# Transformer layer: dilated and latent attention, layer norms, convolutional gated feed-forward

A Trainium2 kernel in Tile, and a series of changes to it. Each change is traced through the code, then its result is given.

The kernel projects the input to queries, keys and values with hi/lo `F32R` splits, then runs eight dilated and eight latent-attention heads, and finishes with an output projection, two layer norms and a gated feed-forward. `attend` walks each head in blocks j = 3, 0, 2, 1. Per block, `turn` transposes probabilities through PSUM into `ph`/`pl`, `mix` multiplies them by the values, and `scores` prepares the next block. Between these pieces, credit from their estimated costs pays for steps of a `fill` generator that projects the operands of later heads. Tile orders the engines and gives slots, chiefly 36 `k4` slots, two each on `ph` and `pl`, and one PSUM slot on `M`.

## The inputs

The reference program's inputs, by name, type and shape:

~~~text
x: float32 [1, 1024, 1024]
w_in: float32 [1024, 1952]
g_cq: float32 [256]
g_ckv: float32 [128]
w_uq: float32 [256, 8, 96]
w_uk: float32 [128, 8, 64]
w_uv: float32 [128, 8, 64]
w_o: float32 [1024, 1024]
ln1_g: float32 [1024]
ln1_b: float32 [1024]
w_up: float32 [1024, 5632]
conv_w: float32 [3, 5632]
conv_b: float32 [5632]
w_down: float32 [2816, 1024]
ln2_g: float32 [1024]
ln2_b: float32 [1024]
~~~

## The kernel

This version passes the check below.

~~~python
import math
from contextlib import ExitStack
import numpy as np
import concourse.bass as bass
from concourse import mybir
F32 = mybir.dt.float32
I32 = mybir.dt.int32
F32R = mybir.dt.float32r
AF = mybir.ActivationFunctionType
ALU = mybir.AluOpType
S = 1024
DM = 1024
NT = S // 128
KT = DM // 128
FF = 2816
NF = FF // 128
HEADS = 8
ALPHA = 2.0 ** 0.25
LN_EPS = 1e-5
RMS_EPS = 1e-6
NEG = -1.0e30
def layer_kernel(tc, xT, xn, wqk, wv, wc, gc, wuq, wuk, wuv, wo, lnv, wup, cw, wdn,
                 ident_d, dtab_d, mask_d, cse_d, cso_d, krt_d, out):
    nc = tc.nc
    ctx = ExitStack()
    with ctx:
        ec = ctx.enter_context
        const = ec(tc.tile_pool(name="const", bufs=1))
        k4 = ec(tc.tile_pool(name="k4", bufs=36))
        rot = ec(tc.tile_pool(name="rot", bufs=2))
        small = ec(tc.tile_pool(name="small", bufs=5))
        ps = ec(tc.tile_pool(name="ps", bufs=1, space=bass.MemoryType.PSUM))
        dram = ec(tc.tile_pool(name="dram", bufs=1, space=bass.MemoryType.DRAM))
        def big(name, shape=(128, 1024), dt=F32):
            return k4.tile(list(shape), dt, tag="k4", name=name)
        def raw(name, shape=(128, 1024)):
            return rot.tile(list(shape), F32, tag="raw", bufs=2, name=name)
        def pt(name, shape=(128, 1024), dt=F32):
            return rot.tile(list(shape), dt, tag="P", bufs=4, name=name)
        def tt(name, shape=(128, 1024), dt=F32):
            return rot.tile(list(shape), dt, tag="T", bufs=2, name=name)
        def wt_tile(name, shape, dt=F32R):
            return rot.tile(list(shape), dt, tag="w", bufs=4, name=name)
        def half(name, tag, shape=(128, 512), dt=F32R):
            return rot.tile(list(shape), dt, tag=tag, bufs=2, name=name)
        def pS(name):
            return ps.tile([128, 1024], F32, tag="S", bufs=2, name=name)
        def pT(name):
            return ps.tile([128, 512], F32, tag="T", bufs=2, name=name)
        def pO(name):
            return ps.tile([128, 512], F32, tag="O", bufs=1, name=name)
        def pM(name):
            return ps.tile([128, 512], F32, tag="M", bufs=1, name=name)
        def split(hi, lo, src):
            nc.scalar.activation(hi, src, AF.Copy)
            nc.vector.tensor_tensor(lo, src, hi.bitcast(F32), op=ALU.subtract)
        def load_split(name, src, shape, alloc=wt_tile):
            r = raw(name + "_r", shape)
            nc.sync.dma_start(r, src)
            hi = alloc(name + "_h", shape, dt=F32R)
            lo = alloc(name + "_l", shape, dt=F32R)
            split(hi, lo, r)
            return hi, lo
        def mm3(acc, a, b, first, last):
            nc.tensor.matmul(acc, a[0], b[0], start=first, stop=False)
            nc.tensor.matmul(acc, a[0], b[1], start=False, stop=False)
            nc.tensor.matmul(acc, a[1], b[0], start=False, stop=last)
        def rsqrt(eng, out, v, n, eps):
            x = small.tile([128, n], F32, tag="rx", bufs=2, name="rx")
            y = small.tile([128, n], F32, tag="ry", bufs=2, name="ry")
            t = small.tile([128, n], F32, tag="rt", bufs=2, name="rt")
            nc.vector.tensor_scalar(x, v, eps, None, op0=ALU.add)
            yi = y.bitcast(I32)
            nc.vector.tensor_scalar(yi, x.bitcast(I32), 1, None, op0=ALU.logical_shift_right)
            nc.vector.tensor_scalar(yi, yi, -1.0, float(0x5F3759DF), op0=ALU.mult, op1=ALU.add)
            for i in range(3):
                eng.tensor_tensor(t, y, y, op=ALU.mult)
                eng.tensor_tensor(t, t, x, op=ALU.mult)
                eng.tensor_scalar(t, t, -0.5, 1.5, op0=ALU.mult, op1=ALU.add)
                eng.tensor_tensor(out if i == 2 else y, y, t, op=ALU.mult)
        ident = const.tile([128, 128], F32, name="ident")
        nc.sync.dma_start(ident, ident_d)
        ones = const.tile([128, 128], F32, name="ones")
        nc.gpsimd.memset(ones, 1.0)
        gcs = const.tile([128, 3], F32, name="gcs")
        nc.sync.dma_start(gcs, gc)
        cws = const.tile([128, 2 * NF, 4], F32, name="cws")
        nc.sync.dma_start(cws, cw)
        oT = [dram.tile([8, 128, 256], F32, name=f"oT{j}") for j in range(4)]
        x1d = [dram.tile([128, DM], F32, name=f"x1d{t}") for t in range(NT)]
        class Head:
            def __init__(self, pair, par, ops, table, scale, vt):
                self.pair, self.par, self.ops, self.table, self.scale, self.vt = pair, par, ops, table, scale, vt
                self.P, self.T, self.acc = {}, {}, {}
            def scores(self, qb):
                W = (qb + 1) * 128
                sc = pS("sc")
                n = 1 if W <= 512 else 2
                w = W // n
                ops = self.ops()
                for i, (Q, K) in enumerate(ops):
                    for c in range(n):
                        nc.tensor.matmul(sc[:, c * 512:c * 512 + w], Q[:, qb * 128:qb * 128 + 128],
                                         K[:, c * w:c * w + w], start=(i == 0), stop=(i == len(ops) - 1))
                scv = sc.rearrange("p (a b) -> p a b", a=2)[:, :n, :w]
                tv = self.table()[:, 1024 - W:1024].rearrange("p (a b) -> p a b", a=n)
                m = small.tile([128, 1], F32, tag="m", name="m")
                nc.vector.tensor_tensor_reduce(out=scv, in0=scv, in1=tv, scale=self.scale(qb), scalar=3.0e38,
                                               op0=ALU.add, op1=ALU.min, accum_out=m)
                p = pt("p")
                den = small.tile([128, 1], F32, tag="den", name="den")
                nc.scalar.activation(p[:, :W].rearrange("p (a b) -> p a b", a=n), scv, AF.Exp,
                                     bias=m, scale=-1.0, accum_out=den)
                rden = small.tile([128, 1], F32, tag="rden", name="rden")
                nc.vector.reciprocal(rden, den)
                nc.gpsimd.tensor_scalar(p[:, :W], p[:, :W], rden, 1.0, op0=ALU.mult, op1=ALU.mult)
                self.P[qb] = p
                return len(ops) * n * max(0.107, w / 2370.0)
            def turn(self, j, b):
                T = pT("T")
                n, plan = 0, []
                for kb in (2 * b, 2 * b + 1):
                    qs = [q for q in (2 * j, 2 * j + 1) if q >= kb]
                    plan.append((kb, n, 128 * len(qs)))
                    for q in qs:
                        nc.tensor.transpose(T[:, n:n + 128], self.P[q][:, kb * 128:kb * 128 + 128], ident)
                        n += 128
                ph, pl = half("ph", "ph"), half("pl", "pl")
                split(ph[:, :n], pl[:, :n], T[:, :n])
                self.T[j, b] = ph, pl, plan
                return n / 1170.0
            def mix(self, j, b):
                if b == 0:
                    self.acc[j] = pO("acc")
                acc = self.acc[j]
                ph, pl, plan = self.T.pop((j, b))
                cost = 0.0
                for kb, o, w in plan:
                    dst = acc[:, 256 - w:256]
                    nc.tensor.matmul(dst, self.vt(kb), ph[:, o:o + w], start=(kb == 0), stop=False)
                    nc.tensor.matmul(dst, self.vt(kb), pl[:, o:o + w], start=False, stop=(kb == 2 * j + 1))
                    cost += 0.216
                if b == j:
                    bot = small.tile([64, 256], F32, tag="bot", bufs=2, name="bot")
                    nc.scalar.activation(bot, acc[64:128, :256], AF.Copy)
                    o = small.tile([128, 256], F32, tag="o", bufs=2, name="o")
                    r = slice(64 * self.par, 64 * self.par + 64)
                    nc.vector.tensor_tensor(o[r], acc[0:64, :256], bot, op=ALU.add)
                    nc.sync.dma_start(oT[j][self.pair, r, :], o[r])
                return cost
        ORDER = (3, 0, 2, 1)
        def pieces(j):
            t = [("turn", b) for b in range(j + 1)]
            x = [("mix", b) for b in range(j + 1)]
            q = [("scores", 0), ("scores", 1)]
            if j == 0:
                return [t[0], q[0], q[1], x[0]]
            r = [t[0], q[0], t[1], x[0], q[1]]
            for b in range(2, j + 1):
                r += [t[b], x[b - 1]]
            return r + [x[j]]
        def run(gen):
            for _ in gen:
                pass
        def chain(*gens):
            for g in gens:
                yield from g
        def attend(heads, fill_of):
            stream = [(i, j) for i in range(len(heads)) for j in ORDER]
            for q in (0, 1):
                heads[0].scores(2 * stream[0][1] + q)
            credit = 0.0
            for k, (i, j) in enumerate(stream):
                h = heads[i]
                if j == ORDER[0]:
                    fill, share, whole = fill_of(i)
                nxt = stream[k + 1] if k + 1 < len(stream) else None
                if nxt and nxt[0] != i and whole:
                    run(fill)
                for what, b in pieces(j):
                    if what == "scores":
                        if nxt is None:
                            continue
                        credit += share * heads[nxt[0]].scores(2 * nxt[1] + b)
                    elif what == "turn":
                        credit += share * h.turn(j, b)
                    else:
                        credit += share * h.mix(j, b)
                    while credit > 0:
                        c = next(fill, None)
                        if c is None:
                            credit = 0.0
                        else:
                            credit -= c
        dq = {}
        def evac_qk(pair, which, g, acc):
            c = slice(g * 512, g * 512 + 512)
            for par in range(2):
                key = (2 * pair + par, which)
                if key not in dq:
                    dq[key] = big(f"d{which}", (128, 1024), F32R)
                t = dq[key]
                a = slice(64 * par, 64 * par + 64)
                b = slice(64 - 64 * par, 128 - 64 * par)
                nc.scalar.activation(t[a, c], acc[a, :], AF.Copy)
                nc.vector.tensor_tensor(t[b, c], acc[a, :], t[a, c].bitcast(F32), op=ALU.subtract)
        def swap_q(head):
            t = dq[(head, 0)]
            u = big("dqs", (128, 1024), F32R)
            nc.gpsimd.dma_start(u[0:64, :], t[64:128, :])
            nc.gpsimd.dma_start(u[64:128, :], t[0:64, :])
            dq[(head, 2)] = u
        xh, xl = [], []
        def load_x(kt):
            r = raw("x_r")
            nc.sync.dma_start(r, xT[kt * 128:kt * 128 + 128, :])
            h, l = big("xh", dt=F32R), big("xl", dt=F32R)
            split(h, l, r)
            xh.append(h)
            xl.append(l)
        def x3(kt, s):
            return xh[kt][:, s], xl[kt][:, s]
        def load_slab(i):
            return load_split("wqk", wqk[i], (128, KT, 128))
        def w3(wt, kt):
            return wt[0][:, kt, :], wt[1][:, kt, :]
        def in_qk(pair, pacc):
            for which in range(2):
                wt = load_slab(2 * pair + which)
                for g in range(2):
                    acc = pacc("acc_qk")
                    for kt in range(KT):
                        mm3(acc, w3(wt, kt), x3(kt, slice(g * 512, g * 512 + 512)), kt == 0, kt == KT - 1)
                        if kt % 2:
                            yield 1.3
                    evac_qk(pair, which, g, acc)
                if which == 0:
                    for par in range(2):
                        swap_q(2 * pair + par)
        def evac_v(vts, t, acc):
            for pr in range(4):
                a = acc[:, pr * 128:pr * 128 + 128].rearrange("p (h e) -> p h e", h=2)
                o = vts[pr][t // 4][:, t % 4]
                nc.scalar.activation(o[:, :, 0:64], a, AF.Copy)
                nc.vector.tensor_tensor(o[:, :, 64:128], a, o[:, :, 0:64].bitcast(F32), op=ALU.subtract)
        def v_tiles(name):
            return [[big(name, (128, 4, 2, 128), F32R) for _ in range(2)] for _ in range(4)]
        def all_banks(name):
            s0, s1, t0, t1, o, m = pS(name), pS(name), pT(name), pT(name), pO(name), pM(name)
            return [s0[:, :512], s0[:, 512:], s1[:, :512], s1[:, 512:], t0, t1, o, m]
        vd = v_tiles("vd")
        accs = all_banks("acc_v")
        for kt in range(KT):
            if kt % 2 == 0:
                wt = load_split("wv", wv[kt // 2], (128, 2, 512))
            load_x(kt)
            for t in range(NT):
                mm3(accs[t], x3(kt, slice(t * 128, t * 128 + 128)), w3(wt, kt % 2), kt == 0, kt == KT - 1)
        for t in range(NT):
            evac_v(vd, t, accs[t])
        run(in_qk(0, pT))
        cT = {}
        KE, KO = {}, {}
        rs = const.tile([128, 16], F32, name="rs")
        rq = const.tile([128, 8], F32, name="rq")
        def in_c():
            ms = const.tile([128, 3, 8], F32, name="ms")
            for b in range(2):
                cT[b] = (big("cTh", dt=F32R), big("cTl", dt=F32R))
            ckf = big("ckf")
            for i in range(4):
                wt = load_split("wc", wc[i], (128, KT, 128))
                if i == 3:
                    krt = big("krt")
                    nc.sync.dma_start(krt, krt_d)
                    for k in range(2):
                        KE[k] = big("KE", dt=F32R)
                        KO[k] = big("KO", dt=F32R)
                for g in range(2):
                    s = slice(g * 512, g * 512 + 512)
                    acc = pM("acc_c")
                    for kt in range(KT):
                        mm3(acc, w3(wt, kt), x3(kt, s), kt == 0, kt == KT - 1)
                        if kt % 2:
                            yield 1.3
                    if i == 3:
                        t0 = half("t0", "ph", (64, 512), F32)
                        t1 = half("t1", "pl", (64, 512), F32)
                        nc.vector.tensor_tensor(t0, acc[0:64, :], krt[0:64, s], op=ALU.mult)
                        nc.vector.tensor_tensor(t1, acc[64:128, :], krt[64:128, s], op=ALU.mult)
                        nc.vector.tensor_tensor(t0, t0, t1, op=ALU.add)
                        split(KO[0][0:64, s], KO[1][0:64, s], t0)
                        nc.scalar.activation(KE[0][64:128, s], t0, AF.Copy)
                        nc.vector.tensor_tensor(KE[1][64:128, s], t0, KO[0][0:64, s].bitcast(F32),
                                                op=ALU.subtract)
                        continue
                    sq = half("sq", "ph", (128, 512), F32)
                    nc.scalar.activation(sq, acc, AF.Square)
                    gs = gcs[:, i:i + 1]
                    if i < 2:
                        h, l = cT[i]
                        nc.scalar.activation(h[:, s], acc, AF.Copy, scale=gs)
                        nc.vector.scalar_tensor_tensor(l[:, s], acc, gs, h[:, s].bitcast(F32),
                                                       op0=ALU.mult, op1=ALU.subtract)
                    else:
                        nc.scalar.activation(ckf[:, s], acc, AF.Copy, scale=gs)
                    T = pT("Tms")
                    for q in range(4):
                        nc.tensor.matmul(T[:, q:q + 1], sq[:, q * 128:q * 128 + 128], ones[:, 0:1],
                                         start=True, stop=True)
                    nc.vector.tensor_copy(ms[:, i, 4 * g:4 * g + 4], T[:, 0:4])
                if i == 2:
                    mv = small.tile([128, 16], F32, tag="mvc", bufs=1, name="mvc")
                    nc.vector.tensor_tensor(mv[:, 0:8], ms[:, 0, :], ms[:, 1, :], op=ALU.add)
                    nc.vector.tensor_scalar(mv[:, 0:8], mv[:, 0:8], 1.0 / 256.0, None, op0=ALU.mult)
                    nc.vector.tensor_scalar(mv[:, 8:16], ms[:, 2, :], 1.0 / 128.0, None, op0=ALU.mult)
                    rsqrt(nc.vector, rs, mv, 16, RMS_EPS)
                    nc.vector.tensor_scalar(rq, rs[:, 0:8], -1.0 / math.sqrt(96.0), None, op0=ALU.mult)
                    yield 1.3
            cT[2] = (big("ckh", dt=F32R), big("ckl", dt=F32R))
            for g in range(2):
                s = slice(g * 512, g * 512 + 512)
                dg = half("dg", "ph", (128, 4, 128), F32)
                T = pT("Tbc")
                for q in range(4):
                    nc.gpsimd.tensor_scalar(dg[:, q, :], ident, rs[:, 8 + 4 * g + q:9 + 4 * g + q], 1.0,
                                            op0=ALU.mult, op1=ALU.mult)
                    nc.tensor.matmul(T[:, q * 128:q * 128 + 128], ones, dg[:, q, :], start=True, stop=True)
                nc.vector.tensor_tensor(ckf[:, s], ckf[:, s], T, op=ALU.mult)
                split(cT[2][0][:, s], cT[2][1][:, s], ckf[:, s])
                yield 1.3
        L = {}
        def mla_prepare():
            L["mask"] = big("mask")
            nc.sync.dma_start(L["mask"], mask_d)
            for i, d in enumerate((cse_d, cso_d)):
                L["cs", i] = big("cs")
                nc.sync.dma_start(L["cs", i], d)
            L["uq"] = [load_split("uq", wuq[i], (128, 1024), big) for i in range(2)]
            uv = load_split("uv", wuv, (128, 512), big)
            L["uk"] = load_split("uk", wuk, (128, 512), big)
            ckv = cT[2]
            L["v"] = v_tiles("vm")
            for t in range(NT):
                acc = pM("acc_vm")
                s = slice(t * 128, t * 128 + 128)
                mm3(acc, (ckv[0][:, s], ckv[1][:, s]), (uv[0], uv[1]), True, True)
                evac_v(L["v"], t, acc)
                yield 0.65
        def mla_qk(h):
            uk, uq, ckv = L["uk"], L["uq"], cT[2]
            c = slice((h // 2) * 128, (h // 2) * 128 + 128)
            for g in range(2):
                s = slice(g * 512, g * 512 + 512)
                acc = pM("acc_k")
                mm3(acc, (uk[0][:, c], uk[1][:, c]), (ckv[0][:, s], ckv[1][:, s]), True, True)
                K, r = (KO, slice(64, 128)) if h % 2 else (KE, slice(0, 64))
                split(K[0][r, s], K[1][r, s], acc[r, :])
                yield 0.65
            c = slice(h * 128, h * 128 + 128)
            qh, ql = big("qh", dt=F32R), big("ql", dt=F32R)
            L["q", h] = qh, ql
            qf = tt("qf")
            for g in range(2):
                s = slice(g * 512, g * 512 + 512)
                acc = pM("acc_q")
                for b in range(2):
                    mm3(acc, (uq[b][0][:, c], uq[b][1][:, c]), (cT[b][0][:, s], cT[b][1][:, s]), b == 0, b == 1)
                nc.vector.tensor_tensor(qf[:, s], acc, L["cs", h % 2][:, s], op=ALU.mult)
                nc.scalar.activation(qh[:, s], qf[:, s], AF.Copy)
                nc.gpsimd.tensor_tensor(ql[:, s], qf[:, s], qh[:, s].bitcast(F32), op=ALU.subtract)
                yield 1.3
        tabs = {}
        def load_tab(h):
            tabs[h] = tt("tab")
            nc.sync.dma_start(tabs[h], dtab_d[h])
        def dil_head(h):
            return Head(4 + h // 2, h % 2,
                        lambda: [(dq[h, 0], dq[h, 1]), (dq[h, 2], dq[h, 1])], lambda: tabs[h],
                        lambda qb: -0.125, lambda kb: vd[h // 2][kb // 4][:, kb % 4, h % 2, :])
        def mla_head(h):
            K = KO if h % 2 else KE
            return Head(h // 2, h % 2,
                        lambda: [(L["q", h][0], K[0]), (L["q", h][0], K[1]), (L["q", h][1], K[0])],
                        lambda: L["mask"], lambda qb: rq[:, qb:qb + 1],
                        lambda kb: L["v"][h // 2][kb // 4][:, kb % 4, h % 2, :])
        wos = []
        def load_wo(n):
            while n and len(wos) < 8:
                wos.append(load_split("wo", wo[len(wos)], (128, 1024), big))
                n -= 1
        lead = chain(in_qk(1, pM), in_qk(2, pM), in_qk(3, pM), in_c(), mla_prepare(), mla_qk(0))
        def fill_of(i):
            if i < 8:
                if i + 1 < 8:
                    load_tab(i + 1)
                return lead, 1.2, i == 7
            h = i - 8
            if h >= 6:
                load_wo(3)
            if h == 7:
                return iter(()), 0.0, False
            return mla_qk(h + 1), 0.4, True
        load_tab(0)
        attend([dil_head(h) for h in range(8)] + [mla_head(h) for h in range(8)], fill_of)
        load_wo(8)
        def load_ln(i):
            r = []
            for k in range(2):
                t = big("lnv")
                nc.sync.dma_start(t, lnv[2 * i + k:2 * i + k + 1, :].to_broadcast([128, DM]))
                r.append(t)
            return r
        ln1 = load_ln(0)
        def layer_norm(hx, gb):
            st = small.tile([128, 2, 6], F32, tag="st", name="st")
            for c in range(2):
                nc.vector.bn_stats(st[:, c, :], hx[:, c * 512:c * 512 + 512])
            mv = small.tile([128, 2], F32, tag="mv", name="mv")
            nc.vector.bn_aggr(mv, st)
            rs = small.tile([128, 1], F32, tag="rs1", name="rs1")
            rsqrt(nc.vector, rs, mv[:, 1:2], 1, LN_EPS)
            nc.vector.tensor_scalar(hx, hx, mv[:, 0:1], rs, op0=ALU.subtract, op1=ALU.mult)
            nc.vector.tensor_tensor(hx, hx, gb[0], op=ALU.mult)
            nc.vector.tensor_tensor(hx, hx, gb[1], op=ALU.add)
        x1T = [[(big("x1h", (128, 2, 512), F32R), big("x1l", (128, 2, 512), F32R)) for _ in range(4)]
               for _ in range(2)]
        for t in range(NT):
            ot = raw("ot", (128, 8, 128))
            nc.sync.dma_start(ot, oT[t // 2][:, :, (t % 2) * 128:(t % 2) * 128 + 128].rearrange("r p t -> p r t"))
            oh, ol = wt_tile("oh", (128, 8, 128)), wt_tile("ol", (128, 8, 128))
            split(oh, ol, ot)
            xr = tt("xr")
            nc.sync.dma_start(xr, xn[t * 128:t * 128 + 128, :])
            acc = pS("acc_o")
            for pr in range(8):
                for c in range(2):
                    s = slice(c * 512, c * 512 + 512)
                    mm3(acc[:, s], (oh[:, pr, :], ol[:, pr, :]), (wos[pr][0][:, s], wos[pr][1][:, s]),
                        pr == 0, pr == 7)
            hx = pt("hx")
            for c in range(2):
                s = slice(c * 512, c * 512 + 512)
                nc.vector.scalar_tensor_tensor(hx[:, s], xr[:, s], ALPHA, acc[:, s], op0=ALU.mult, op1=ALU.add)
            layer_norm(hx, ln1)
            nc.sync.dma_start(x1d[t], hx)
            g, tq = t // 4, t % 4
            for c in range(2):
                T = pT("Tx")
                for i in range(4):
                    nc.tensor.transpose(T[:, i * 128:i * 128 + 128],
                                        hx[:, (4 * c + i) * 128:(4 * c + i) * 128 + 128], ident)
                for kp in range(2):
                    h, l = x1T[g][2 * c + kp]
                    src = T[:, kp * 256:kp * 256 + 256].rearrange("p (a b) -> p a b", a=2)
                    split(h[:, :, tq * 128:tq * 128 + 128], l[:, :, tq * 128:tq * 128 + 128], src)
        act = []
        def up(i):
            wt = load_split("wup", wup[i], (128, KT, 128))
            acc = pS("acc_u")
            for g in range(2):
                for kt in range(KT):
                    h, l = x1T[g][kt // 2]
                    mm3(acc[:, g * 512:g * 512 + 512], w3(wt, kt), (h[:, kt % 2, :], l[:, kt % 2, :]),
                        kt == 0, kt == KT - 1)
            y = pt("y")
            nc.scalar.activation(y, acc, AF.Identity, scale=cws[:, i, 2:3], bias=cws[:, i, 3:4])
            nc.vector.scalar_tensor_tensor(y[:, 1:], acc[:, :S - 1], cws[:, i, 1:2], y[:, 1:],
                                           op0=ALU.mult, op1=ALU.add)
            nc.vector.scalar_tensor_tensor(y[:, 2:], acc[:, :S - 2], cws[:, i, 0:1], y[:, 2:],
                                           op0=ALU.mult, op1=ALU.add)
            return y
        for f in range(NF):
            ya = up(2 * f)
            yg = up(2 * f + 1)
            nc.scalar.activation(yg, yg, AF.Gelu_apprx_tanh)
            a = big("act") if f < 20 else tt("act")
            nc.vector.tensor_tensor(a, ya, yg, op=ALU.mult)
            act.append(a)
        ln2 = load_ln(1)
        TAIL = 4
        def residual(t, acc):
            xr = pt("x1r")
            nc.sync.dma_start(xr, x1d[t])
            hx = big("h2")
            for c in range(2):
                s = slice(c * 512, c * 512 + 512)
                nc.vector.scalar_tensor_tensor(hx[:, s], xr[:, s], ALPHA, acc[c], op0=ALU.mult, op1=ALU.add)
            return hx
        def finish(t, hx):
            layer_norm(hx, ln2)
            nc.sync.dma_start(out[t * 128:t * 128 + 128, :], hx)
        pending = []
        for g in range(2):
            banks = all_banks("acc_d")
            accs = [banks[2 * i:2 * i + 2] for i in range(4)]
            def down(f, tq, wt, ah, al):
                s = slice(tq * 128, tq * 128 + 128)
                for c in range(2):
                    d = slice(c * 512, c * 512 + 512)
                    mm3(accs[tq][c], (ah[:, s], al[:, s]), (wt[0][:, d], wt[1][:, d]), f == 0, f == NF - 1)
            held = []
            for f in range(NF):
                tail = g == 1 and f >= NF - TAIL
                wt = load_split("wdn", wdn[f], (128, 1024), big if tail else wt_tile)
                if tail:
                    hl = big("ahl", (128, 2, 512), F32R)
                    ah, al = hl[:, 0, :], hl[:, 1, :]
                else:
                    ah, al = half("ah", "ph"), half("al", "pl")
                split(ah, al, act[f][:, g * 512:g * 512 + 512])
                if tail:
                    held.append((f, wt, ah, al))
                else:
                    for tq in range(4):
                        down(f, tq, wt, ah, al)
                if g == 1 and f % 4 == 2 and pending:
                    finish(*pending.pop(0))
            for tq in range(4):
                for f, wt, ah, al in held:
                    down(f, tq, wt, ah, al)
                hx = residual(4 * g + tq, accs[tq])
                if g == 0:
                    pending.append((tq, hx))
                else:
                    finish(4 + tq, hx)
def _constants():
    f = np.float32
    ident = np.eye(128, dtype=f)
    d = (np.arange(128)[:, None] + 896 - np.arange(1024)[None, :]).astype(np.float64)
    c = (((d >= 0) & (d <= 128)).astype(np.float64) + ((d >= 0) & (d <= 512) & (d % 4 == 0))
         + ((d >= 0) & (d % 16 == 0)))
    lnc = np.log(np.where(c > 0, c, 1.0))
    dtab = np.stack([np.where(c > 0, 8.0 * (lnc - 2.0 ** -(h + 1) * d), NEG) for h in range(8)]).astype(f)
    mask = np.where(d >= 0, 0.0, NEG).astype(f)
    freqs = (10000.0 ** (-(np.arange(16) / 16.0))).astype(f)
    ang = (np.arange(S, dtype=f)[:, None] * freqs[None, :]).astype(np.float64)
    cos, sin = np.cos(ang).astype(f), np.sin(ang).astype(f)
    n = np.concatenate([cos, cos, -sin, sin], axis=1)
    krt = np.concatenate([cos.T] * 4 + [-sin.T, sin.T] * 2, axis=0)
    one = np.ones((64, S), f)
    cse = np.concatenate([one, n.T], axis=0)
    cso = np.concatenate([n.T, one], axis=0)
    return ident, dtab, mask, np.ascontiguousarray(cse), np.ascontiguousarray(cso), krt
def _lay_out(x, w_in, g_cq, g_ckv, w_uq, w_uk, w_uv, w_o, ln1_g, ln1_b, w_up, conv_w, conv_b, w_down,
             ln2_g, ln2_b):
    A = lambda a: np.ascontiguousarray(np.asarray(a))
    x, w_in, w_uq = A(x)[0], A(w_in), A(w_uq)
    def slab(w):
        return w.reshape(KT, 128, w.shape[1]).transpose(1, 0, 2)
    qk = []
    for pr in range(4):
        for b in (416, 928):
            qk.append(slab(w_in[:, b + 128 * pr:b + 128 * pr + 128]))
    wv = w_in[:, 1440:1952].reshape(4, 2, 128, 512).transpose(0, 2, 1, 3)
    kr, ks = w_in[:, 384:416], np.concatenate([w_in[:, 400:416], w_in[:, 384:400]], axis=1)
    wc = np.stack([slab(w) for w in (w_in[:, :128], w_in[:, 128:256], w_in[:, 256:384],
                                     np.concatenate([kr, kr, ks, ks], axis=1))])
    gc = np.concatenate([A(g_cq), A(g_ckv)]).reshape(3, 128).T
    uq = []
    for h in range(8):
        w = w_uq[:, h]
        rope = np.concatenate([w[:, 64:96], w[:, 80:96], w[:, 64:80]], axis=1)
        uq.append(np.concatenate([w[:, :64], rope] if h % 2 == 0 else [rope, w[:, :64]], axis=1))
    wuq = np.concatenate(uq, axis=1).reshape(2, 128, 1024)
    lnv = np.stack([A(ln1_g), A(ln1_b), A(ln2_g), A(ln2_b)])
    w_up = A(w_up)
    wup, cwl = [], []
    cwb = np.concatenate([A(conv_w), A(conv_b)[None]], axis=0)
    for f in range(NF):
        for b in (0, FF):
            c = slice(b + 128 * f, b + 128 * f + 128)
            wup.append(slab(w_up[:, c]))
            cwl.append(cwb[:, c].T)
    cw = np.stack(cwl, axis=1)
    ident, dtab, mask, cse, cso, krt = _constants()
    return [x.T, x, np.stack(qk), wv, wc, gc, wuq, A(w_uk).reshape(128, 512), A(w_uv).reshape(128, 512),
            A(w_o).reshape(8, 128, 1024), lnv, np.stack(wup), cw, A(w_down).reshape(NF, 128, 1024),
            ident, dtab, mask, cse, cso, krt]
_NAMES = ["xT", "xn", "wqk", "wv", "wc", "gc", "wuq", "wuk", "wuv", "wo", "lnv", "wup", "cw", "wdn",
          "ident", "dtab", "mask", "cse", "cso", "krt"]
def kernel(**inputs):
    import concourse.bacc as _bacc
    import concourse.tile as _tile
    from concourse.bass_utils import run_bass_kernel_spmd as _run
    nc = _bacc.Bacc("TRN2", target_bir_lowering=False, num_devices=1)
    arrays, args = {}, []
    for name, a in zip(_NAMES, _lay_out(**inputs)):
        a = np.ascontiguousarray(a)
        arrays[f"in_{name}"] = a
        args.append(nc.dram_tensor(f"in_{name}", a.shape, mybir.dt.from_np(a.dtype), kind="ExternalInput").ap())
    args.append(nc.dram_tensor("out_0", (1, S, DM), F32, kind="ExternalOutput").ap())
    with _tile.TileContext(nc) as tc:
        layer_kernel(tc, *args[:-1], args[-1].rearrange("b s d -> (b s) d"))
    r = _run(nc, [arrays], core_ids=[0])
    return r.results[0]["out_0"]
~~~

## The check

Each version is built for the chip and then run in the instruction-level simulator with its race detector on. The run must end, and the outputs must be finite and agree with the reference within bounds. A version can fail by a data race (a PSUM bank conflict among them), a semaphore race, a deadlock, NaN or inf, wrong values, a read of memory that it has not written, or a refusal by the build. The simulator fills memory that was never written with NaN and refuses most reads of bytes that still belong to an earlier tile. Tile gives a tile its slot at its first write; tiles of one tag take their slots in the order in which the code first writes them, while other ready work may be reordered; a deadlock over slots is found when the kernel is built.

## Change 1, to the kernel above

~~~diff
--- before.py
+++ after.py
@@ -1,4 +1,5 @@
 import math
+from itertools import islice
 from contextlib import ExitStack
 import numpy as np
 import concourse.bass as bass
@@ -41,6 +42,8 @@
             return rot.tile(list(shape), dt, tag="T", bufs=2, name=name)
         def wt_tile(name, shape, dt=F32R):
             return rot.tile(list(shape), dt, tag="w", bufs=4, name=name)
+        def quart(name, tag, shape=(128, 256)):
+            return small.tile(list(shape), F32, tag=tag, bufs=2, name=name)
         def half(name, tag, shape=(128, 512), dt=F32R):
             return rot.tile(list(shape), dt, tag=tag, bufs=2, name=name)
         def pS(name):
@@ -141,9 +144,9 @@
                     nc.tensor.matmul(dst, self.vt(kb), pl[:, o:o + w], start=False, stop=(kb == 2 * j + 1))
                     cost += 0.216
                 if b == j:
-                    bot = small.tile([64, 256], F32, tag="bot", bufs=2, name="bot")
+                    bot = quart("bot", "bot", (64, 256))
                     nc.scalar.activation(bot, acc[64:128, :256], AF.Copy)
-                    o = small.tile([128, 256], F32, tag="o", bufs=2, name="o")
+                    o = quart("o", "o")
                     r = slice(64 * self.par, 64 * self.par + 64)
                     nc.vector.tensor_tensor(o[r], acc[0:64, :256], bot, op=ALU.add)
                     nc.sync.dma_start(oT[j][self.pair, r, :], o[r])
@@ -175,7 +178,8 @@
                 if j == ORDER[0]:
                     fill, share, whole = fill_of(i)
                 nxt = stream[k + 1] if k + 1 < len(stream) else None
-                if nxt and nxt[0] != i and whole:
+                ahead = stream[k + 2] if k + 2 < len(stream) else None
+                if ahead and ahead[0] != i and whole:
                     run(fill)
                 for what, b in pieces(j):
                     if what == "scores":
@@ -284,18 +288,21 @@
                         if kt % 2:
                             yield 1.3
                     if i == 3:
-                        t0 = half("t0", "ph", (64, 512), F32)
-                        t1 = half("t1", "pl", (64, 512), F32)
-                        nc.vector.tensor_tensor(t0, acc[0:64, :], krt[0:64, s], op=ALU.mult)
-                        nc.vector.tensor_tensor(t1, acc[64:128, :], krt[64:128, s], op=ALU.mult)
-                        nc.vector.tensor_tensor(t0, t0, t1, op=ALU.add)
-                        split(KO[0][0:64, s], KO[1][0:64, s], t0)
-                        nc.scalar.activation(KE[0][64:128, s], t0, AF.Copy)
-                        nc.vector.tensor_tensor(KE[1][64:128, s], t0, KO[0][0:64, s].bitcast(F32),
-                                                op=ALU.subtract)
+                        for c in range(2):
+                            u = slice(g * 512 + c * 256, g * 512 + c * 256 + 256)
+                            a = acc[:, c * 256:c * 256 + 256]
+                            t0, t1 = quart("t0", "o"), quart("t1", "bot", (64, 256))
+                            nc.vector.tensor_tensor(t0[0:64], a[0:64], krt[0:64, u], op=ALU.mult)
+                            nc.vector.tensor_tensor(t1, a[64:128], krt[64:128, u], op=ALU.mult)
+                            nc.vector.tensor_tensor(t1, t0[0:64], t1, op=ALU.add)
+                            split(KO[0][0:64, u], KO[1][0:64, u], t1)
+                            nc.scalar.activation(KE[0][64:128, u], t1, AF.Copy)
+                            nc.vector.tensor_tensor(KE[1][64:128, u], t1, KO[0][0:64, u].bitcast(F32),
+                                                    op=ALU.subtract)
                         continue
-                    sq = half("sq", "ph", (128, 512), F32)
-                    nc.scalar.activation(sq, acc, AF.Square)
+                    sqs = [quart("sq", "o") for _ in range(2)]
+                    for c in range(2):
+                        nc.scalar.activation(sqs[c], acc[:, c * 256:c * 256 + 256], AF.Square)
                     gs = gcs[:, i:i + 1]
                     if i < 2:
                         h, l = cT[i]
@@ -306,7 +313,7 @@
                         nc.scalar.activation(ckf[:, s], acc, AF.Copy, scale=gs)
                     T = pT("Tms")
                     for q in range(4):
-                        nc.tensor.matmul(T[:, q:q + 1], sq[:, q * 128:q * 128 + 128], ones[:, 0:1],
+                        nc.tensor.matmul(T[:, q:q + 1], sqs[q // 2][:, (q % 2) * 128:(q % 2) * 128 + 128], ones[:, 0:1],
                                          start=True, stop=True)
                     nc.vector.tensor_copy(ms[:, i, 4 * g:4 * g + 4], T[:, 0:4])
                 if i == 2:
@@ -320,12 +327,12 @@
             cT[2] = (big("ckh", dt=F32R), big("ckl", dt=F32R))
             for g in range(2):
                 s = slice(g * 512, g * 512 + 512)
-                dg = half("dg", "ph", (128, 4, 128), F32)
                 T = pT("Tbc")
                 for q in range(4):
-                    nc.gpsimd.tensor_scalar(dg[:, q, :], ident, rs[:, 8 + 4 * g + q:9 + 4 * g + q], 1.0,
+                    dg = quart("dg", "o", (128, 128))
+                    nc.gpsimd.tensor_scalar(dg, ident, rs[:, 8 + 4 * g + q:9 + 4 * g + q], 1.0,
                                             op0=ALU.mult, op1=ALU.mult)
-                    nc.tensor.matmul(T[:, q * 128:q * 128 + 128], ones, dg[:, q, :], start=True, stop=True)
+                    nc.tensor.matmul(T[:, q * 128:q * 128 + 128], ones, dg, start=True, stop=True)
                 nc.vector.tensor_tensor(ckf[:, s], ckf[:, s], T, op=ALU.mult)
                 split(cT[2][0][:, s], cT[2][1][:, s], ckf[:, s])
                 yield 1.3
@@ -389,12 +396,14 @@
             while n and len(wos) < 8:
                 wos.append(load_split("wo", wo[len(wos)], (128, 1024), big))
                 n -= 1
-        lead = chain(in_qk(1, pM), in_qk(2, pM), in_qk(3, pM), in_c(), mla_prepare(), mla_qk(0))
+        cgen = in_c()
+        lead = [(in_qk(1, pM), 1.05), (in_qk(2, pM), 1.05), (chain(in_qk(3, pM), islice(cgen, 16)), 2.0),
+                (chain(cgen, mla_prepare(), mla_qk(0)), 1.7)]
         def fill_of(i):
             if i < 8:
                 if i + 1 < 8:
                     load_tab(i + 1)
-                return lead, 1.2, i == 7
+                return lead[i // 2] + (i % 2 == 1,)
             h = i - 8
             if h >= 6:
                 load_wo(3)
@@ -402,7 +411,8 @@
                 return iter(()), 0.0, False
             return mla_qk(h + 1), 0.4, True
         load_tab(0)
-        attend([dil_head(h) for h in range(8)] + [mla_head(h) for h in range(8)], fill_of)
+        with tc.manual_schedule(engines={mybir.EngineType.PE}):
+            attend([dil_head(h) for h in range(8)] + [mla_head(h) for h in range(8)], fill_of)
         load_wo(8)
         def load_ln(i):
             r = []
~~~

The attention loop is placed under `tc.manual_schedule` for PE, `lead` becomes four per-pair fills drained one block earlier, and `in_c`'s `sq`, `t0`, `t1` and `dg` move to `quart` tiles. Two things are to be checked: whether every `k4` slot a fill's evacuation needs is released by PE work earlier in code order, and whether the two-slot `o` and `bot` tags serve `in_c` and `mix` without a circular wait.

`vd` takes 8 `k4` slots, `xh` and `xl` 16, each pair's `dq` tiles 6, so pairs 0 and 1 make 36. Each fill is emptied within its two heads. The second starts after pair 0's 6 `dq` and 2 `vd` tiles are released and reaches 34. The third starts at 26 and adds 6 for pair 3 and 4 for `cT`: 36. The fourth starts at 28 and adds `ckf`, `krt`, four `KE`/`KO` and two `cT[2]`: 36. The `x` tiles, `ckf` and `krt` then go, leaving 18. `mla_prepare` adds 19, but its last four come past 27.3 of credit, a head giving 1.7 × 12.253 = 20.8, so head 6's three are free, and `mla_qk(0)`'s two reach at most 36. Every release comes from earlier code.

On tag `o`, the two `sq` are read by the four matmuls into `T`, each `dg` by its own matmul, `t0` by VectorE, `o` by its DMA. On `bot`, VectorE and ScalarE read. Each last reader precedes the next claimant of its slot, so no later `mix` is needed.

Verdict: it passes the check.

Result: the version passed the check.

## Change 2, to the kernel above

~~~diff
--- before.py
+++ after.py
@@ -1,4 +1,5 @@
 import math
+from itertools import islice
 from contextlib import ExitStack
 import numpy as np
 import concourse.bass as bass
@@ -175,7 +176,8 @@
                 if j == ORDER[0]:
                     fill, share, whole = fill_of(i)
                 nxt = stream[k + 1] if k + 1 < len(stream) else None
-                if nxt and nxt[0] != i and whole:
+                ahead = stream[k + 2] if k + 2 < len(stream) else None
+                if ahead and ahead[0] != i and whole:
                     run(fill)
                 for what, b in pieces(j):
                     if what == "scores":
@@ -402,7 +404,8 @@
                 return iter(()), 0.0, False
             return mla_qk(h + 1), 0.4, True
         load_tab(0)
-        attend([dil_head(h) for h in range(8)] + [mla_head(h) for h in range(8)], fill_of)
+        with tc.manual_schedule(engines={mybir.EngineType.PE}):
+            attend([dil_head(h) for h in range(8)] + [mla_head(h) for h in range(8)], fill_of)
         load_wo(8)
         def load_ln(i):
             r = []
~~~

The `attend` call is placed under `tc.manual_schedule` for PE, and the draining of `fill` is tested against `stream[k + 2]` instead of `stream[k + 1]`. Two things are to be checked: whether each `ph` slot that `sq` or `dg` needs is released by PE work earlier in code order, and whether the `k4` slots for `lead`'s `dq` tiles are released before the PE instructions that depend on them.

`sq` comes from `half("sq", "ph", (128, 512), F32)`, and `ph` has 2 slots. `turn` takes one and only `mix` releases it; `pieces` puts `turn` b before `mix` b-1, so both are held between them. The `sq` for `i` = 1, `g` = 1 is emitted at step 65 of `lead`, once credit passes 64 × 1.3 = 83.2. Five heads give 5 × 1.2 × 12.253 = 73.52. In head 5, block j = 2, the sum is 82.89 before `turn` 2 and 83.29 after it.

So `sq` needs a slot while `turn` 1 and `turn` 2 hold both. `mix` 1 would free one, but PE keeps code order and must first run the matmul into `T[:, q:q + 1]`, which reads the unwritten `sq`. The circle is closed.

The `dq` slots hold. Pair 2's tiles start in head 1's last block, after its last `scores`. Pair 3's first four use five slots from head 2 and `vd[0]`, and its last two follow head 3's last `scores`.

Verdict: it deadlocks.

Result: the version deadlocked.

~~~text
DeadlockException: Deadlock detected!
Tile sq_2584 (needed by I-2585, InstActivation from kernel.py::300) is waiting for a slot of tag 'ph' of pool 'rot' (bufs=2); all of that tag's slots are held by ph_2550, ph_2580.
Tile uv_r_3235 (needed by I-3236, InstDMACopy from kernel.py::60) is waiting for a slot of tag 'raw' of pool 'rot' (bufs=2); all of that tag's slots are held by uq_r_3223, uq_r_3229.
If the tiles on a line above must be live at the same time, raise bufs= for their tag or give some of them another tag.
  line 596, in kernel: with _tile.TileContext(nc) as tc:
~~~

## Change 3, on top of change 1

~~~diff
--- before.py
+++ after.py
@@ -178,8 +178,7 @@
                 if j == ORDER[0]:
                     fill, share, whole = fill_of(i)
                 nxt = stream[k + 1] if k + 1 < len(stream) else None
-                ahead = stream[k + 2] if k + 2 < len(stream) else None
-                if ahead and ahead[0] != i and whole:
+                if nxt and nxt[0] != i and whole:
                     run(fill)
                 for what, b in pieces(j):
                     if what == "scores":
~~~

The drain of `fill` is again decided by `stream[k + 1]`, so a `whole` fill is run out before a head's last block rather than its last two. Two things are to be checked: whether the next head's `dq` or `L["q", h]` operands are written before its first `scores`, and whether the `k4` slots needed by the later-drained fill are released by PE work earlier in code order.

`run(fill)` stands before the `pieces(j)` loop, and the next head's first `scores` are issued in that loop during a head's last block, j = 1. There `nxt[0] != i`, so a `whole` fill is emitted completely first. Heads 1, 3 and 5 finish the next pair's `dq`, head 7 finishes `mla_qk(0)`, and heads 8 to 14 finish `L["q", h]` for the next. Heads 0, 2, 4 and 6 are followed by a head of their own pair, whose `dq` exist.

Steps move only later within the same two heads, so `k4` can be counted at pair boundaries. Pairs 0 and 1 make 8 + 16 + 12 = 36. The second fill starts at 28 and ends at 34. The third starts at 26 and adds 6 `dq` and 4 `cT`: 36. The fourth starts at 28 and adds 8: 36. With the `x` tiles, `ckf` and `krt` gone, 18 remain. The 19 of `mla_prepare` end in head 7, after head 6's three are released, and `mla_qk(0)`'s two reach at most 36. Every release comes from earlier code.

Verdict: it passes the check.

Result: the version passed the check.

## Change 4, to the kernel above

~~~diff
--- before.py
+++ after.py
@@ -394,7 +394,7 @@
             if i < 8:
                 if i + 1 < 8:
                     load_tab(i + 1)
-                return lead, 1.2, i == 7
+                return lead, 1.45, i == 7
             h = i - 8
             if h >= 6:
                 load_wo(3)
~~~

The share of attention cost credited to `lead` during the first eight heads rises from 1.2 to 1.45. Two things are to be checked: whether the `k4` slots that `in_qk`, `in_c` and `mla_prepare` need at their new positions can be released without waiting on those fills, and whether `sq` and `dg` on tag `ph` can be written and released without blocking the `turn` tiles that follow them.

At step 45 of `lead`, past 57.2 of credit, pair 3's second `d1` is wanted. Written so far are 8 `vd`, 16 `xh`/`xl` and 24 `dq`, less pair 0's 6, head 2's 3 and 2 `vd`: 37 for 36 slots. Three heads give 3 × 1.45 × 12.253 = 53.3, so this is head 3's first block, while its `dq` are last read by `scores` in its third. PE may reorder ready work here. Those `scores` have their operands and use tags on which no fill tile waits, so they run and free three slots. In head 6, `mla_prepare`'s 19 tiles and `mla_qk(0)`'s two meet 18 free slots, and head 6's `scores` free three.

The first `sq` stands at step 53, in head 3's last block, after those `scores`. It is released by four matmuls into `T`, and `dg` by its four `ones` matmuls; neither needs a later `turn`. Where `turn` tiles hold both `ph` slots, their `mix` has `ph`, `pl` and `vt` written and may pass the matmul that waits for `sq`.

Verdict: it passes the check.

Result: the version passed the check.

## Change 5, on top of change 4

~~~diff
--- before.py
+++ after.py
@@ -1,4 +1,5 @@
 import math
+from itertools import islice
 from contextlib import ExitStack
 import numpy as np
 import concourse.bass as bass
@@ -402,7 +403,8 @@
                 return iter(()), 0.0, False
             return mla_qk(h + 1), 0.4, True
         load_tab(0)
-        attend([dil_head(h) for h in range(8)] + [mla_head(h) for h in range(8)], fill_of)
+        with tc.manual_schedule(engines={mybir.EngineType.PE}):
+            attend([dil_head(h) for h in range(8)] + [mla_head(h) for h in range(8)], fill_of)
         load_wo(8)
         def load_ln(i):
             r = []
~~~

The `attend` call is placed under `tc.manual_schedule` for PE, with `lead` kept as one chain at share 1.45; `islice` is imported but unused. Two things are to be checked: whether each `dq` and `cT` tile's `k4` slot is released by PE work preceding the fill matmuls that depend on it, and whether `sq` and `dg` obtain `ph` slots without needing a later `mix`.

`in_qk` takes 16 steps of 1.3 and first writes its `d1` tiles at its step 13, so pair 3's come at step 45 of `lead`, past 57.2 of credit. Heads 0 to 2 give 3 × 1.45 × 12.253 = 53.30; in head 3's first block the sum is 57.08 after `mix` 1 and 57.56 after `turn` 3. By then 8 `vd`, 16 `xh`/`xl` and 24 `dq` are asked for, and pair 0's 6, head 2's 3 and 2 `vd` are released: 37 for 36 slots. Head 7's `d1` has none.

Its activation reads the `acc_qk` in the only `M` slot, so the next `acc_qk` matmul waits. PE keeps code order. Head 3's `dq` would be freed by its last `scores` in block j = 2, the `vd` tiles by later `mix`, the `x` tiles by `in_c`. All stand behind the waiting matmul: `k4` slot, `scores`, matmul, `M` slot, `d1`, `k4` slot.

The first `sq` stands at step 53, behind the halted step, so `ph` is not reached.

Verdict: it deadlocks.

Result: the version deadlocked.

~~~text
DeadlockException: Deadlock detected!
Tile tab_2076 (needed by I-2077, InstDMACopy from kernel.py::377) is waiting for a slot of tag 'T' of pool 'rot' (bufs=2); all of that tag's slots are held by tab_1341, tab_1715.
Tile wc_h_2130 (needed by I-2132, InstActivation from kernel.py::56) is waiting for a slot of tag 'w' of pool 'rot' (bufs=4); all of that tag's slots are held by wc_h_1915, wc_l_1916, wqk_h_1689, wqk_l_1690.
Tile wc_r_2615 (needed by I-2616, InstDMACopy from kernel.py::60) is waiting for a slot of tag 'raw' of pool 'rot' (bufs=2); all of that tag's slots are held by wc_r_2128, wc_r_2350.
Tile acc_qk_1801 (needed by I-1802, InstMatmult from kernel.py::66) is waiting for a slot of tag 'M' of pool 'ps' (bufs=1); all of that tag's slots are held by acc_qk_1693.
[cut]
~~~

## Change 6, to the kernel above

~~~diff
--- before.py
+++ after.py
@@ -1,4 +1,5 @@
 import math
+from itertools import islice
 from contextlib import ExitStack
 import numpy as np
 import concourse.bass as bass
@@ -41,6 +42,8 @@
             return rot.tile(list(shape), dt, tag="T", bufs=2, name=name)
         def wt_tile(name, shape, dt=F32R):
             return rot.tile(list(shape), dt, tag="w", bufs=4, name=name)
+        def quart(name, tag, shape=(128, 256)):
+            return small.tile(list(shape), F32, tag=tag, bufs=2, name=name)
         def half(name, tag, shape=(128, 512), dt=F32R):
             return rot.tile(list(shape), dt, tag=tag, bufs=2, name=name)
         def pS(name):
@@ -175,7 +178,8 @@
                 if j == ORDER[0]:
                     fill, share, whole = fill_of(i)
                 nxt = stream[k + 1] if k + 1 < len(stream) else None
-                if nxt and nxt[0] != i and whole:
+                ahead = stream[k + 2] if k + 2 < len(stream) else None
+                if ahead and ahead[0] != i and whole:
                     run(fill)
                 for what, b in pieces(j):
                     if what == "scores":
@@ -389,12 +393,14 @@
             while n and len(wos) < 8:
                 wos.append(load_split("wo", wo[len(wos)], (128, 1024), big))
                 n -= 1
-        lead = chain(in_qk(1, pM), in_qk(2, pM), in_qk(3, pM), in_c(), mla_prepare(), mla_qk(0))
+        cgen = in_c()
+        lead = [(in_qk(1, pM), 1.05), (in_qk(2, pM), 1.05), (chain(in_qk(3, pM), islice(cgen, 16)), 2.0),
+                (chain(cgen, mla_prepare(), mla_qk(0)), 1.7)]
         def fill_of(i):
             if i < 8:
                 if i + 1 < 8:
                     load_tab(i + 1)
-                return lead, 1.2, i == 7
+                return lead[i // 2] + (i % 2 == 1,)
             h = i - 8
             if h >= 6:
                 load_wo(3)
@@ -402,7 +408,8 @@
                 return iter(()), 0.0, False
             return mla_qk(h + 1), 0.4, True
         load_tab(0)
-        attend([dil_head(h) for h in range(8)] + [mla_head(h) for h in range(8)], fill_of)
+        with tc.manual_schedule(engines={mybir.EngineType.PE}):
+            attend([dil_head(h) for h in range(8)] + [mla_head(h) for h in range(8)], fill_of)
         load_wo(8)
         def load_ln(i):
             r = []
~~~

`lead` becomes four per-pair fills with their own shares, drained one block earlier, and `attend` runs under `tc.manual_schedule` for PE; `quart` is defined but not called. Two things are to be checked: whether `k4` slots for each fill are released by PE work earlier in code order, and whether `sq` and `dg` on tag `ph` obtain slots without needing a `mix` later in that order.

Pairs 0 and 1 with 8 `vd` and 16 `x` tiles fill 36 `k4` slots. Each fill runs out within its two heads. The second therefore starts at 28 and ends at 34, and the third starts at 26 and adds 6 `dq` and 4 `cT`, which is 36. Each release is earlier in code, so `k4` holds this far.

`sq` is a `half` tile on tag `ph`, which has 2 slots; `turn` takes one and `mix` releases it. `credit` is 0 when head 4 begins, since the second fill is spent. The first `sq` is emitted at step 21 of the third fill, past 20 × 1.3 = 26.0. Head 4 gives 2.0 × 12.253 = 24.51; in head 5, `turn` 0 and one `scores` bring 25.81, and `turn` 1 brings 26.68.

So `sq` stands after `turn` 1 and before `mix` 0, with both slots held. `mix` 0 would free one, but PE keeps code order, and the matmul into `T[:, q:q + 1]` that reads `sq` stands first. Each waits for the other.

Verdict: it deadlocks.

Result: the version deadlocked.

~~~text
DeadlockException: Deadlock detected!
Tile tab_2654 (needed by I-2655, InstDMACopy from kernel.py::380) is waiting for a slot of tag 'T' of pool 'rot' (bufs=2); all of that tag's slots are held by tab_1872, tab_2289.
Tile wc_h_2677 (needed by I-2679, InstActivation from kernel.py::58) is waiting for a slot of tag 'w' of pool 'rot' (bufs=4); all of that tag's slots are held by wc_h_2239, wc_h_2414, wc_l_2240, wc_l_2415.
Tile uq_r_3181 (needed by I-3182, InstDMACopy from kernel.py::62) is waiting for a slot of tag 'raw' of pool 'rot' (bufs=2); all of that tag's slots are held by wc_r_2675, wc_r_2915.
Tile sq_2326 (needed by I-2327, InstActivation from kernel.py::302) is waiting for a slot of tag 'ph' of pool 'rot' (bufs=2); all of that tag's slots are held by ph_2296, ph_2322.
[cut]
~~~
